# A change to a kernel

A Trainium2 kernel in Tile. Each change is traced through the code before it is run; then its result is given, and at the end why.

## The inputs

From the reference program:

~~~python
D_MODEL = 1024
BATCH = 1
SEQ = 512
DEPTH = 2
GRID_W = 64
CTX_LEN = 256
HEAD_DIM = 64
ATTN_DIM = D_MODEL // 2
N_Q_HEADS = ATTN_DIM // HEAD_DIM
N_KV_HEADS = N_Q_HEADS // 4
Q_PER_KV = N_Q_HEADS // N_KV_HEADS
KV_DIM = N_KV_HEADS * HEAD_DIM
GMLP_DIM = D_MODEL - ATTN_DIM
GMLP_GROUP_DIM = 128
N_GMLP_GROUPS = GMLP_DIM // GMLP_GROUP_DIM
CHUNK = 128
MIX_DIM = ATTN_DIM + GMLP_DIM
IN_DIM = ATTN_DIM + 2 * KV_DIM + 2 * GMLP_DIM
FF_DIM = 4 * D_MODEL
Q_BLOCK = 128
ROPE_THETA = 10000.0
EPS = 1e-6
N_MOD = 6
kernel_name = "hybrid_gmlp_gqa_prefix_dit"
_drawn_inputs = setup_inputs
def setup_inputs(seed: int = 0) -> dict:
    key = jax.random.key(seed)
    ks = jax.random.split(key, 17)
    f32 = jnp.float32
    nrm = lambda k, shape, s: (jax.random.normal(k, shape, f32) * s)
    gain = lambda k, shape: 1.0 + 0.02 * jax.random.normal(k, shape, f32)
    return {
        "x": nrm(ks[0], (BATCH, SEQ, D_MODEL), 1.0),
        "c": nrm(ks[1], (BATCH, D_MODEL), 1.0),
        "ctx": nrm(ks[2], (BATCH, CTX_LEN, D_MODEL), 1.0),
        "c_ctx": nrm(ks[3], (D_MODEL,), 1.0),
        "w_mod": nrm(ks[4], (DEPTH, D_MODEL, N_MOD * D_MODEL), D_MODEL ** -0.5),
        "b_mod": nrm(ks[5], (DEPTH, N_MOD * D_MODEL), 0.02),
        "norm1_g": gain(ks[6], (DEPTH, D_MODEL)),
        "w_in": nrm(ks[7], (DEPTH, D_MODEL, IN_DIM), D_MODEL ** -0.5),
        "q_norm_g": gain(ks[8], (DEPTH, HEAD_DIM)),
        "k_norm_g": gain(ks[9], (DEPTH, HEAD_DIM)),
        "gmlp_norm_g": gain(ks[10], (DEPTH, GMLP_DIM)),
        "w_spatial": nrm(ks[11], (DEPTH, N_GMLP_GROUPS, CHUNK, CHUNK), CHUNK ** -0.5),
        "b_spatial": gain(ks[12], (DEPTH, N_GMLP_GROUPS, CHUNK)),
        "w_out": nrm(ks[13], (DEPTH, MIX_DIM, D_MODEL), MIX_DIM ** -0.5),
        "norm2_g": gain(ks[14], (DEPTH, D_MODEL)),
        "w_ff1": nrm(ks[15], (DEPTH, D_MODEL, FF_DIM), D_MODEL ** -0.5),
        "w_ff2": nrm(ks[16], (DEPTH, FF_DIM, D_MODEL), FF_DIM ** -0.5),
    }
def setup_inputs(seed=0):
    import zlib
    import numpy as np
    out = dict(_drawn_inputs(seed))
    spreads = {}
    factors = {'ctx': 3.367,
     'norm1_g': 4.145,
     'q_norm_g': 8.0,
     'k_norm_g': 8.0,
     'gmlp_norm_g': 7.095,
     'b_spatial': 7.271,
     'norm2_g': 2.863}
    for name, (base, spread) in spreads.items():
        noise = np.random.default_rng([zlib.crc32(name.encode()), seed]).standard_normal(out[name].shape)
        drawn = base * np.exp(spread * noise) if base else spread * noise
        out[name] = __import__('jax').numpy.asarray(drawn.astype(out[name].dtype))
    for name, factor in factors.items():
        out[name] = (out[name] * factor).astype(out[name].dtype)
    return out
~~~

## The kernel

This version passes the check below. Parts that the changes do not touch are left out, as marked.

~~~python
from contextlib import ExitStack, nullcontext
import numpy as np
import concourse.bass as bass
import concourse.tile as tile
from concourse import mybir
from concourse._compat import with_exitstack
F32 = mybir.dt.float32
F32R = mybir.dt.float32r
I32 = mybir.dt.int32
AF = mybir.ActivationFunctionType
ALU = mybir.AluOpType
AX = mybir.AxisListType
D = 1024
KT = 8
SEQ = 512
CTX = 256
T = SEQ + CTX
DEPTH = 2
HD = 64
EPS = 1e-6
GELU_A = 0.044715
GELU_S = GELU_A * float(np.sqrt(2.0 / np.pi))
PK1 = {"c": (0, 8), "cc": (8, 16), "bmod": (16, 112), "ng": (112, 144), "gn": (144, 152), "ident": (152, 280), "sel": (280, 312)}
PK2 = {"qg": (0, 64), "kg": (64, 128), "bs": (128, 640)}
LATE = (3, None)
PAR = {"KF": 1, "XO": 1, "MS": 3, "KB": 6, "S0": 200.0, "S2": 1.0, "BK": 1, "CS": 0, "S1": 2400.0, "NS": 2, "CX": 0,
       "FM0": 'DA', "FM1": '', "FC": 7, "MP": [0, 1], "YC": [0, 1], "YK": [0], "RM": {}, "WP": ['out1', 'out0'],
       "QP": [1], "R1": [1], "R2": [1], "SK": [0], "VG": [], "VL": [0], "LP": {}, "SQ": 0, "CL": 0, "MQ": 0,
       "FG0": [[0, 1], [2, 3]], "FG1": [[0, 1], [2], [3]], "QK0": 10000.0, "QK1": 9300.0, "TURN0": 3600.0,
       "TURN1": 5800.0, "G0": 13600.0, "G1": 22100.0, "T0": 6600.0, "T1": 7000.0, "TC": 1000.0, "PV0": 3100.0,
       "PV1": 9800.0, "NC": 21600.0, "REL": 4100.0, "MV": 260.0, "NP": 14, "P0": 1600.0, "P1": 3400.0, "PC": 1300.0,
       "N001": 3500.0, "N010": 1800.0, "N011": 2000.0, "N101": 2600.0, "N110": 2000.0, "N111": 3900.0}
def once(fn):
    left = [fn]
    return lambda: left.pop()() if left else None
class Flow:
    def __init__(self):
        self.vt = 0.0
        self.todo = []
        self.n = 0
        self.fillers = []
        self.busy = False
    def defer(self, delay, fn):
        self.n += 1
        self.todo.append((self.vt + delay, self.n, fn))
        self.todo.sort(key=lambda e: e[:2])
    def tick(self, ns=0.0):
        self.vt += ns
        if self.busy:
            return
        self.busy = True
        while self.todo and self.todo[0][0] <= self.vt:
            self.todo.pop(0)[2]()
        self.busy = False
    def fill(self, until):
        while self.vt < until:
            if not self.fillers:
                nxt = min([until] + [e[0] for e in self.todo])
                self.vt = max(self.vt, nxt)
            else:
                try:
                    if next(self.fillers[0]) == "wait":
                        nxt = min([until] + [e[0] for e in self.todo])
                        self.vt = max(self.vt, nxt)
                except StopIteration:
                    self.fillers.pop(0)
            self.tick()
    def fill0(self, until):
        while self.vt < until:
            self.vt = max(self.vt, min([until] + [e[0] for e in self.todo]))
            self.tick()
    def step(self):
        while self.fillers:
            try:
                if next(self.fillers[0]) != "wait":
                    break
                return
            except StopIteration:
                self.fillers.pop(0)
        self.tick()
    def drain(self):
        while self.todo:
            self.fill(self.todo[0][0] + 1e-6)
    def run_fillers(self):
        while self.fillers:
            self.fill(self.vt + 1.0)
FILL0 = "mmoooooooomomom.mom.mom.mom.mo.oo"
EARLY = [f"A{i}" for i in range(7, 3, -1)] + [f"B{i}" for i in range(7)] + ["C0", "C1"] + [f"A{i}" for i in range(7, 3, -1)]
PLAN = (("w0", "w1", "x0", "kv", "A0", "u2", "A1", "A2", "x1", "B0", "B1", "B2"),
        ("u0", "u3", "A0", "A1", "kv", "u1", "u2", "B0", "B1"))
def block_order():
    o = []
    mod = lambda j: [("mod", 0, j, kb) for kb in range(0, 4, 1 if j < 4 else 2)]
    tok = lambda l, g: [("tok", l, g, kb) for kb in range(2)]
    for l in range(DEPTH):
        if l == 0:
            o += mod(0) + mod(2) + tok(0, 0)[:1] + mod(1) + mod(3) + [("ctx",)] * (not PAR["XO"]) + tok(0, 0)[1:] + [("ctx",)] * PAR["XO"]
        else:
            o += tok(l, 0)
        for s in PLAN[l]:
            if s[0] in "uw":
                o.append(("u", l, int(s[1])))
            elif s in ("A0", "B0"):
                o += tok(l, 3 if s == "A0" else 4)
        o += tok(l, 1) + tok(l, 2)
        if LATE[l] is not None:
            o.append(("u", l, LATE[l]))
        if l == 0:
            o += mod(4) + mod(5)
            rest = mod(6) + mod(7) + mod(8) + mod(9) + mod(10) + mod(11)
            n = 0
            for c in FILL0:
                if c == "m":
                    o.append(rest.pop(0))
                elif c == "o":
                    if n % 4 == 0:
                        o.append(("out", 0, 0, n // 4))
                    n += 1
            o += rest
        else:
            o += [("out", l, 0, nb) for nb in range(4)]
        o += [("out", l, 1, nb) for nb in range(4)]
        o += [("ff1", l, m) for m in range(4)]
        for ch in range(8):
            if ch < 7:
                o.append(("ff1", l, ch * 4 + 4))
            o += [("ff2", l, ch, nb) for nb in range(4)]
            if ch < 7:
                o += [("ff1", l, ch * 4 + 4 + i) for i in range(1, 4)]
    return o
@with_exitstack
def trunk(ctx: ExitStack, tc: tile.TileContext, xT, pk1, pk2, rope, wsT, w_mod, w_tok, w_u, w_out, w_ff1, w_ff2, outT):
    nc = tc.nc
    vec, act, pe, pool_e = nc.vector, nc.scalar, nc.tensor, nc.gpsimd
    fl = Flow()
    const = ctx.enter_context(tc.tile_pool(name="const", bufs=1))
    units = ctx.enter_context(tc.tile_pool(name="units", bufs=1))
    ring = ctx.enter_context(tc.tile_pool(name="ring", bufs=1))
    tmp = ctx.enter_context(tc.tile_pool(name="tmp", bufs=1))
    psum = ctx.enter_context(tc.tile_pool(name="psum", bufs=1, space=bass.MemoryType.PSUM))
    seq = [0]
    def nm(s):
        seq[0] += 1
        return f"{s}_{seq[0]}"
    def unit(tag, shape, dt=F32R):
        return units.tile(shape, dt, tag=tag, name=nm(tag))
    def tw(shape, dt=F32):
        return tmp.tile(shape, dt, tag="w", name=nm("w"), bufs=3)
    def tsm(shape, dt=F32):
        return tmp.tile(shape, dt, tag="s", name=nm("s"), bufs=3)
    def tk(shape, dt=F32R):
        return tmp.tile(shape, dt, tag="k", name=nm("k"), bufs=1)
    def small(n, dt=F32, tag="m", bufs=9):
        return tmp.tile([128, n], dt, tag=tag, name=nm(tag), bufs=bufs)
    def pa():
        return psum.tile([128, 1024], F32, tag="a", name=nm("pa"), bufs=2)
    def pb(shape=(128, 512)):
        return psum.tile(list(shape), F32, tag="b", name=nm("pb"), bufs=2)
    def pt(shape=(128, 512)):
        return psum.tile(list(shape), F32, tag="t", name=nm("pt"), bufs=2)
    def mm(out, a, b, start, stop, n):
        pe.matmul(out, a, b, start=start, stop=stop)
        fl.vt += max(n / 2.4, 113.0) + 3.0
    def split(hi, lo, src, eng=None):
        act.copy(hi, src)
        (eng or vec).tensor_tensor(out=lo, in0=src, in1=hi.bitcast(F32), op=ALU.subtract)
    order = block_order()
    dram = {"mod": w_mod, "tok": w_tok, "u": w_u, "out": w_out, "ff1": w_ff1, "ff2": w_ff2}
    state = {"pos": 0, "live": 0, "freed": 0}
    ready = []
    RING = 4
    held = []
    def convert():
        if held:
            split(*held.pop(0))
    def pump():
        while state["live"] < RING and state["pos"] < len(order):
            key = order[state["pos"]]
            if key == ("ctx",):
                for i in range(4):
                    nc.sync.dma_start(X[i][:, :, SEQ:T], xT[i][:, :, SEQ:T])
                state["pos"] += 1
                continue
            src = dram[key[0]]
            for i in key[1:]:
                src = src[i]
            early = EARLY[state["pos"]] if state["pos"] < len(EARLY) else None
            if early:
                raw = unit(early, [128, 1024], F32)
            elif key[0] == "mod":
                two = [ring.tile([128, 1024], F32, tag=t, name=nm(t), bufs=RING) for t in ("hi", "lo")]
                for i in range(2):
                    nc.sync.dma_start(two[i], w_mod[0, key[2], key[3] + i])
                ready.append((key, *two))
                state["pos"] += 1
                state["live"] += 1
                continue
            else:
                raw = ring.tile([128, 1024], F32, tag="raw", name=nm("raw"), bufs=2)
            nc.sync.dma_start(raw, src)
            if key[0] == "mod":
                ready.append((key, raw, None))
                state["pos"] += 1
                continue
            hi = ring.tile([128, 1024], F32R, tag="hi", name=nm("hi"), bufs=RING)
            lo = ring.tile([128, 1024], F32R, tag="lo", name=nm("lo"), bufs=RING)
            if held is None:
                split(hi, lo, raw, pool_e if "%s%d" % key[:2] in PAR["WP"] else vec)
            else:
                held.append((hi, lo, raw))
            ready.append((key, hi, lo))
            state["pos"] += 1
            state["live"] += 1
    def settle():
        state["live"] -= state["freed"]
        state["freed"] = 0
        pump()
    def take(*key):
        if not ready:
            settle()
        k, hi, lo = ready.pop(0)
        assert k == key, (k, key)
        return hi, lo
    def release(n=1):
        state["freed"] += n
        fl.defer(PAR["REL"], settle)
    def rsqrt(v, n, l=0):
        if l:
            y = small(n)
            pool_e.tensor_tensor(out=y, in0=v, in1=mhalf[:, 0:n], op=ALU.pow)
            return y
        yi = small(n, I32)
        vec.tensor_scalar(yi, v.bitcast(I32), -0.5, 1595932665.0, op0=ALU.mult, op1=ALU.add)
        y = yi.bitcast(F32)
        t, r = small(n), small(n)
        vec.tensor_tensor(out=t, in0=y, in1=y, op=ALU.mult)
        vec.scalar_tensor_tensor(out=t, in0=t, scalar=-0.703952253, in1=v, op0=ALU.mult, op1=ALU.mult)
        vec.scalar_tensor_tensor(out=y, in0=t, scalar=1.681914091, in1=y, op0=ALU.add, op1=ALU.mult)
        vec.tensor_tensor(out=t, in0=y, in1=y, op=ALU.mult)
        vec.tensor_tensor(out=r, in0=t, in1=v, op=ALU.mult)
        vec.tensor_scalar(t, r, 0.375, -1.25, op0=ALU.mult, op1=ALU.add)
        vec.tensor_tensor(out=t, in0=t, in1=r, op=ALU.mult)
        vec.scalar_tensor_tensor(out=y, in0=t, scalar=1.875, in1=y, op0=ALU.add, op1=ALU.mult)
        return y
    c1 = const.tile([128, 312], F32, name="c1")
    nc.sync.dma_start(c1, pk1)
    P1 = lambda k: c1[:, PK1[k][0]:PK1[k][1]]
    ident = P1("ident")
    ones = const.tile([128, 128], F32, name="ones")
    pool_e.memset(ones, 1.0)
    mhalf = const.tile([128, 8], F32, name="mhalf")
    pool_e.memset(mhalf, -0.5)
    X = [unit(f"X{i}", [128, 2, T], F32) for i in range(4)]
# ... lines 254 to 256 left out
    sc = const.tile([128, 8, 2], F32, name="silu")
    cin = c1[:, 0:16].rearrange("p (c k) -> p k c", c=2)
    act.activation(sc, cin, AF.Tanh, scale=0.5)
    vec.scalar_tensor_tensor(out=sc, in0=sc, scalar=1.0, in1=cin, op0=ALU.add, op1=ALU.mult)
    vec.tensor_scalar_mul(sc, sc, 0.5)
    S32 = const.tile([128, 8, 32], F32, name="S32")
    vec.tensor_copy(S32.rearrange("p k (r c) -> p k r c", c=2), sc.unsqueeze(2).broadcast_to([128, 8, 16, 2]))
    modT = [const.tile([128, 48, 2], F32, name=f"modT{l}") for l in range(DEPTH)]
    Amod = [[const.tile([128, 8, 2], F32, name=f"A{l}{w}") for w in range(2)] for l in range(DEPTH)]
    def mod_chunk(l, j, lag=1200.0):
        ps = pb()
        ns = PAR["NS"] if j < 4 else 4
        rows = ns * 32
        for kb in range(0, 4, ns // 2):
# ... lines 271 to 282 left out
        def fin():
            p4 = pt((128, 4, 2))
            for a in range(4):
                pe.matmul(p4[a * 32:a * 32 + 32], P1("sel")[0:rows], tr[0:rows].rearrange("p (m a i) -> p a m i", m=4, a=4)[:, a, :, 0:2], start=True, stop=True)
            mod_store(l, j, p4)
# ... lines 288 to 292 left out
    def mod_wide(l):
        raw = tk([128, 2, 512], F32)
        def load(i):
            j, k = divmod(i, KT)
            if j < 12:
                (nc.gpsimd if PAR["MQ"] else nc.sync).dma_start(raw[:, k % 2, :], w_mod[l, j, k // 2][:, (k % 2) * 512:(k % 2) * 512 + 512])
        load(0)
        for j in range(12):
# ... lines 301 to 332 left out
            if nc_ == 1:
                yield
    def mod_store(l, j, src, nc_=2):
        b0 = PK1["bmod"][0] + l * 48 + j * 4
        vec.tensor_tensor(out=modT[l][:, j * 4:j * 4 + 4, 0:nc_], in0=src, in1=c1[:, b0:b0 + 4].unsqueeze(2).broadcast_to([128, 4, nc_]), op=ALU.add)
        if j // 2 in (1, 4):
            w, k0 = (0 if j // 2 == 1 else 1), (j % 2) * 4
            g0 = PK1["ng"][0] + (l * 2 + w) * 8 + k0
            vec.scalar_tensor_tensor(out=Amod[l][w][:, k0:k0 + 4, 0:nc_], in0=modT[l][:, j * 4:j * 4 + 4, 0:nc_], scalar=1.0,
                                     in1=c1[:, g0:g0 + 4].unsqueeze(2).broadcast_to([128, 4, nc_]), op0=ALU.add, op1=ALU.mult)
    cx = kv0 = None
    ET = mybir.EngineType
    EN = {"D": ET.DVE, "P": ET.PE, "A": ET.Activation, "G": ET.Pool}
    def region(name):
        e = PAR["RM"].get(name, "")
        return tc.manual_schedule(engines={EN[c] for c in e}) if e else nullcontext()
    def run(gen):
        for _ in gen:
            fl.tick()
    class Norm:
        def __init__(self, l, w, off, n, cond):
            self.l, self.w, self.off, self.n, self.cond = l, w, off, n, cond
            self.acc = None
            self.tagn = 1 << (2 * l + w)
        def step(self, k):
            off, n = self.off, self.n
            if k == 0:
                tg = "acc0" if off == 0 else "acc1"
                self.acc = tmp.tile([128, n], F32, tag=tg, name=nm(tg), bufs=1)
                act.activation(self.acc, xk(0)[:, off:off + n], AF.Square)
                return
            sq = (tw if self is cx and PAR['SQ'] else tsm)([128, n])
            act.activation(sq, xk(k)[:, off:off + n], AF.Square)
            eng = pool_e if k < 7 and PAR["NP"] & self.tagn or self is cx else vec
            eng.tensor_tensor(out=self.acc, in0=self.acc, in1=sq, op=ALU.add)
# ... lines 368 to 382 left out
        def diag(self, r):
            nt = self.n // 128
            self.dg = tw([128, nt, 128])
            vec.tensor_copy(self.dg, r.unsqueeze(2).broadcast_to([128, nt, 128]))
        def bcast(self):
            self.bc = pt()
            for t in range(self.n // 128):
                pe.transpose(self.bc[:, t * 128:t * 128 + 128], self.dg[:, t, :], ident)
        def apply(self, h, ks=range(KT), between=None):
            l, w, off, n, cond = self.l, self.w, self.off, self.n, self.cond
            B = lambda k: modT[l][:, w * 24 + k, cond:cond + 1]
            def low(k, t):
                (pool_e if k % 2 < PAR['LP'].get('%d%d%d' % (l, w, off // 256), 0) else vec).scalar_tensor_tensor(out=h[k][:, 1, off:off + n], in0=t, scalar=B(k), in1=h[k][:, 0, off:off + n].bitcast(F32), op0=ALU.add, op1=ALU.subtract)
            last = None
            for k in ks:
                t = tsm([128, n])
                vec.scalar_tensor_tensor(out=t, in0=xk(k)[:, off:off + n], scalar=Amod[l][w][:, k, cond:cond + 1], in1=self.bc[:, 0:n], op0=ALU.mult, op1=ALU.mult)
                act.activation(h[k][:, 0, off:off + n], t, AF.Identity, bias=B(k))
                if last:
                    low(*last)
# ... lines 403 to 406 left out
        def finish_later(self, h, d1=None):
            def one():
                self.sums()
                fl.defer(d1 or PAR["N1%d%d" % (self.l, self.w)], two)
            def two():
                self.bcast()
                self.apply(h)
            fl.defer(PAR["N0%d%d" % (self.l, self.w)], one)
    class TokProj:
        def __init__(self, l, grp, h, npair, sink):
            self.h, self.npair, self.sink, self.left = h, npair, sink, npair
            self.key = ("tok", l, grp)
            self.wb = {}
            self.early = PAR["BK"] == 1 and kv0 is None
        def passes(self, k):
            if k // 4 not in self.wb:
                self.wb[k // 4] = take(*self.key, k // 4)
            hi, lo = self.wb[k // 4]
            c = slice((k % 4) * 256, (k % 4 + 1) * 256)
            hk = self.h[k]
            return lambda ts: ((hk[:, 0, ts], hi[:, c]), (hk[:, 0, ts], lo[:, c]), (hk[:, 1, ts], hi[:, c]))
        def bank(self, tp):
            ps = (pt if self.early else pb)((128, 2, 256))
            self.left -= 1
            for t in range(2):
                ts = slice((tp * 2 + t) * 128, (tp * 2 + t + 1) * 128)
                for k in range(KT):
                    for i, (a, b) in enumerate(self.passes(k)(ts)):
                        mm(ps[:, t, :], a, b, k == 0 and i == 0, k == KT - 1 and i == 2, 256)
                    if k % 4 == 3:
                        if self.left == 0 and t == 1:
                            release()
                        fl.tick()
            self.sink(tp, ps)
            fl.tick()
        def wide(self, ks=range(KT)):
            if 0 in ks:
                self.left -= 2
                self.ps = [pa().rearrange("p (t n) -> p t n", t=2) for _ in range(2)]
            for k in ks:
                for t in range(4):
                    ts = slice(t * 128, t * 128 + 128)
                    for i, (a, b) in enumerate(self.passes(k)(ts)):
                        mm(self.ps[t // 2][:, t % 2, 0:256], a, b, k == 0 and i == 0, k == KT - 1 and i == 2, 256)
                fl.tick()
            if KT - 1 in ks:
                for tp in range(2):
                    self.sink(tp, self.ps[tp][:, :, 0:256])
    DENSE = {0: ((0, 384), (384, 384)), 1: ((0, 512),)}
    def fm_mms(dst, pairs, off, n):
        tot, i = 3 * len(pairs), 0
        for whi, wlo, rhi, rlo in pairs:
            for a, b in ((whi, rhi), (whi, rlo), (wlo, rhi)):
                mm(dst, a, b[:, off:off + n], i == 0, i == tot - 1, n)
                i += 1
    def w8(wb, R):
        whi, wlo = wb
        return [(whi[:, k * 128:k * 128 + 128], wlo[:, k * 128:k * 128 + 128], R[k][:, 0, :], R[k][:, 1, :]) for k in range(KT)]
    def w4(wb, m, R):
        whi, wlo = wb
        o = (m % 2) * 128
        return [(whi[:, k * 256 + o:k * 256 + o + 128], wlo[:, k * 256 + o:k * 256 + o + 128], R[k][:, 0, :], R[k][:, 1, :]) for k in range(4)]
    def consts(l):
        k2 = const.tile([128, 640], F32, tag="k2", name=nm("k2"))
        nc.scalar.dma_start(k2, pk2[l])
        P2 = lambda k: k2[:, PK2[k][0]:PK2[k][1]]
        cs = tw([128, 2, 4, 32])
        nc.scalar.dma_start(cs, rope)
        G = const.tile([128, 2, 2, 4, 64], F32, tag="G", name=nm("G"))
# ... lines 476 to 482 left out
        wr = ring.tile([128, 512], F32, tag="raw", name=nm("raw"), bufs=2)
        nc.sync.dma_start(wr, wsT[l])
        ws = const.tile([128, 2, 512], F32R, tag="ws", name=nm("ws"))
        split(ws[:, 0, :], ws[:, 1, :], wr)
        vec.tensor_scalar_mul(P2("bs"), P2("bs"), 0.5)
        gnh = const.tile([128, 4], F32, tag="gnh", name=nm("gnh"))
# ... lines 489 to 491 left out
    def layer(l, h, nxt, K, kv=None, kv0=0):
        last = l == DEPTH - 1
        TQ = SEQ if last else T
        NP = TQ // 256
        dense = DENSE[l]
        nd, dn = len(dense), dense[0][1]
        P2, G, ws, gnh = K
        kA = unit("B0", [128, 2, T])
        kB = unit("B1", [128, 2, T])
        V = unit("B2", [128, 6, 2, 128])
        Q = []
        def qk(ps4, tp, nh, which):
            sq = tsm([128, 2, nh, 64])
            act.activation(sq, ps4, AF.Square)
            ss = small(2 * nh)
            vec.tensor_reduce(out=ss.rearrange("p (a b) -> p a b", b=nh), in_=sq, axis=AX.X, op=ALU.add)
            t1 = tw([128, 2, nh, 64])
            if tp < 2:
                bcast = lambda a: a.unsqueeze(2).broadcast_to([128, 2, nh, a.shape[-1]])
                vec.tensor_tensor(out=t1, in0=ps4, in1=bcast(G[:, which, 0, tp * 2:tp * 2 + 2, :]), op=ALU.mult)
                t2 = tsm([128, 2, nh, 64])
                for hf in range(2):
                    o, i = slice(hf * 32, hf * 32 + 32), slice(32 - hf * 32, 64 - hf * 32)
                    vec.tensor_tensor(out=t2[:, :, :, o], in0=ps4[:, :, :, i], in1=bcast(G[:, which, 1, tp * 2:tp * 2 + 2, o]), op=ALU.mult)
                (pool_e if l in PAR['R1'] else vec).tensor_tensor(out=t1, in0=t1, in1=t2, op=ALU.add)
            else:
                g = P2(("qg", "kg")[which]).unsqueeze(1).unsqueeze(1).broadcast_to([128, 2, nh, 64])
                vec.tensor_tensor(out=t1, in0=ps4, in1=g, op=ALU.mult)
            vec.tensor_scalar(ss, ss, 1.0 / HD, EPS, op0=ALU.mult, op1=ALU.add)
            r = rsqrt(ss, 2 * nh, l)
            (pool_e if l in PAR['R2'] else vec).tensor_tensor(out=t1, in0=t1, in1=r.rearrange("p (a b) -> p a b", b=nh).unsqueeze(3).broadcast_to([128, 2, nh, 64]), op=ALU.mult)
            return t1
        def stack(t1, nh, which):
            stk = tk([128, 2, nh, 192 if which else 128])
            act.copy(stk[:, :, :, 0:64], t1)
            (pool_e if l in PAR['SK'] else vec).tensor_tensor(out=stk[:, :, :, 64:128], in0=t1, in1=stk[:, :, :, 0:64].bitcast(F32), op=ALU.subtract)
            if which:
                act.copy(stk[:, :, :, 128:192], t1)
            return stk
        def turn(stk, tp, plan):
            for dst, hs in plan:
                p = pt()
                for i, (hh, c0) in enumerate(hs):
                    for t in range(2):
                        o = i * 256 + t * 128
                        pe.transpose(p[:, o:o + 128], stk[:, t, hh, c0:c0 + 128].bitcast(F32), ident)
                act.copy(dst[:, :, tp * 256:tp * 256 + 256], p.rearrange("p (h t) -> p h t", h=2))
            fl.vt += 110.0 * 4 * len(plan)
        turns = []
        def turned(t1, nh, which, tp, plan):
            late = []
            @once
            def one():
                stk = stack(t1, nh, which)
                late.append(once(lambda: turn(stk, tp, plan)))
                fl.defer(PAR["TURN%d" % l], late[0])
            def all_of_it():
                one()
                late[0]()
            turns.append(all_of_it)
            fl.defer(PAR["QK%d" % l], one)
        def sink_kv(tp, ps):
            t1 = qk(ps[:, :, 0:128].rearrange("p t (h d) -> p t h d", d=64), tp, 2, 1)
            vps = ps[:, :, 128:256].rearrange("p t (h d) -> p t h d", d=64)
            vd = V[:, tp * 2:tp * 2 + 2]
            act.copy(vd[:, :, :, 0:64], vps)
            vec.tensor_tensor(out=vd[:, :, :, 64:128], in0=vps, in1=vd[:, :, :, 0:64].bitcast(F32), op=ALU.subtract)
            turned(t1, 2, 1, tp, [(kA, [(0, 0), (1, 0)]), (kB, [(0, 64), (1, 64)])])
        def sink_q(grp):
            def f(tp, ps):
                if tp == 0:
                    for f_ in mixes if grp else ():
                        f_()
                    if not grp:
                        for f_ in mixes[0:NP]:
                            f_()
                        for g in range(2):
                            split_gm(g, f"G{g}", pool_e)
                    Q.extend(unit(f"B{3 + grp * 2 + i}", [128, 2, T]) for i in range(2))
                t1 = qk(ps.rearrange("p t (h d) -> p t h d", d=64), tp, 4, 0)
                turned(t1, 4, 0, tp, [(Q[grp * 2 + i], [(2 * i, 0), (2 * i + 1, 0)]) for i in range(2)])
            return f
        if kv is None:
            kv = TokProj(l, 0, h, 3, None)
        kv.sink = sink_kv
        with region('kv%d' % l):
            kv.wide(range(kv0, KT))
        U = [unit(f"C{i}", [128, 2, T], F32) for i in range(2)]
        def gelu2(dst, src, shape):
            t = tsm(shape)
            act.activation(t, src, AF.Square)
            vec.scalar_tensor_tensor(out=t, in0=t, scalar=1.0 / GELU_A, in1=src, op0=ALU.add, op1=ALU.mult)
            act.activation(t, t, AF.Tanh, scale=GELU_S)
            if dst is None:
                dst = t
            vec.scalar_tensor_tensor(out=dst, in0=t, scalar=1.0, in1=src, op0=ALU.add, op1=ALU.mult)
            return dst
        upart = {}
        def u_part(m, part):
            off, n = ((0, SEQ), (SEQ, CTX))[part]
            if part == 0:
                upart[m] = take("u", l, m)
            ps = (pt if PAR["BK"] == 2 and m and not part else pb)()[:, 0:n]
            fm_mms(ps, w8(upart[m], h), off, n)
            if part:
                release()
            fl.tick()
            gelu2(U[m // 2][:, m % 2, off:off + n], ps, [128, n])
        def u_tile(m):
            wb = take("u", l, m)
            ps = pb() if nd == 1 and m < 2 else pa()
            for i, (off, n) in enumerate(dense):
                fm_mms(ps[:, i * 512:i * 512 + n], w8(wb, h), off, n)
                if i == nd - 1:
                    release()
                fl.tick()
                u, src = U[m // 2][:, m % 2, off:off + n], ps[:, i * 512:i * 512 + n]
                if m == LATE[l]:
                    v = gelu2(None, src, [128, n])
                    pool_e.tensor_tensor(out=u, in0=v, in1=u, op=ALU.mult)
                else:
                    gelu2(u, src, [128, n])
        mixes = []
        def sink_g(gp):
            def f(tp, ps):
                v = gelu2(None, ps.rearrange("p t n -> p (t n)"), [128, 512])
                st = small(24, tag="bn", bufs=2).rearrange("p (a b) -> p a b", b=6)
                mv = small(8, tag="mv", bufs=2).rearrange("p (a b) -> p a b", b=2)
                for i in range(4):
                    vec.bn_stats(out=st[:, i, :], in_=v[:, i * 128:i * 128 + 128])
                    vec.bn_aggr(out=mv[:, i, :], in_=st[:, i, :])
                ve = small(4)
                vec.tensor_scalar(ve, mv[:, :, 1], 4 * EPS, None, op0=ALU.add)
                r = rsqrt(ve, 4, l)
                for i in range(4):
                    (pool_e if l in PAR['VG'] else vec).tensor_scalar(v[:, i * 128:i * 128 + 128], v[:, i * 128:i * 128 + 128], mv[:, i, 0:1], r[:, i:i + 1], op0=ALU.subtract, op1=ALU.mult)
                if len(mixes) > 1:
                    mixes[-2]()
                vg = unit(("B5", "B6")[len(mixes) % 2], [128, 2, 512])
                split(vg[:, 0, :], vg[:, 1, :], v, pool_e if l in PAR['VL'] else vec)
                @once
                def mixing():
                    mx = pt((128, 2, 256))
                    for g in range(2):
                        for t in range(2):
                            c = slice(t * 256 + g * 128, t * 256 + g * 128 + 128)
                            w = slice((gp * 2 + g) * 128, (gp * 2 + g) * 128 + 128)
                            for i, (a, b) in enumerate(((0, 0), (0, 1), (1, 0))):
                                mm(mx[:, g, t * 128:t * 128 + 128], vg[:, a, c], ws[:, b, w], i == 0, i == 2, 128)
                    u = U[gp][:, :, tp * 256:tp * 256 + 256]
                    e = tsm([128, 2, 256])
                    for g in range(2):
                        G_ = gp * 2 + g
                        to = u if G_ == LATE[l] else e
                        vec.scalar_tensor_tensor(out=to[:, g, :].rearrange("p (t q) -> p t q", t=2), in0=mx[:, g, :].rearrange("p (t q) -> p t q", t=2),
                                                 scalar=gnh[:, G_:G_ + 1], in1=P2("bs")[:, G_ * 128:G_ * 128 + 128].unsqueeze(1).broadcast_to([128, 2, 128]),
                                                 op0=ALU.mult, op1=ALU.add)
                    gs = [g for g in range(2) if gp * 2 + g != LATE[l]]
                    gs = slice(gs[0], gs[-1] + 1)
                    pool_e.tensor_tensor(out=u[:, gs], in0=e[:, gs], in1=u[:, gs], op=ALU.mult)
                mixes.append(mixing)
                fl.defer(PAR["G%d" % l], mixing)
            return f
        GM = []
        def split_gm(g, home, eng):
            gm = unit(home, [128, 2, T])
            src = U[g // 2][:, g % 2, 0:TQ]
            act.copy(gm[:, 0, 0:TQ], src)
            eng.tensor_tensor(out=gm[:, 1, 0:TQ], in0=src, in1=gm[:, 0, 0:TQ].bitcast(F32), op=ALU.subtract)
            GM.append(gm)
        with region('proj%d' % l):
            gproj = {}
            for s in PLAN[l]:
                if s[0] == "u":
                    u_tile(int(s[1]))
                elif s[0] in "wx":
                    u_part(int(s[1]), "wx".index(s[0]))
                elif s == "kv":
                    kv.bank(2)
                else:
                    gp = "AB".index(s[0])
                    if s[1] == "0":
                        gproj[gp] = TokProj(l, 3 + gp, h, NP, sink_g(gp))
                    gproj[gp].bank(int(s[1]))
        with region('q%d' % l):
            for g in range(2):
                qp = TokProj(l, 1 + g, h, NP, sink_q(g))
                for tp in range(NP):
                    qp.bank(tp)
            if LATE[l] is not None:
                u_tile(LATE[l])
        def make_gm():
            for g in range(2, 4):
                split_gm(g, f"A{g}", pool_e if g > 2 or l == 0 else vec)
        def gate(i, m, off, n, src):
            for a, b, cond in ((0, SEQ, 0), (SEQ, T, 1)):
                s, e = max(a, off), min(b, off + n)
                if s < e:
                    xs = xk(m)[:, s:e]
                    vec.scalar_tensor_tensor(out=xs, in0=src[:, s - off:e - off], scalar=modT[l][:, i * 8 + m, cond:cond + 1], in1=xs, op0=ALU.mult, op1=ALU.add)
        def proj4(keys, R, i, passes, bank, post=None, gates=None):
            wbs = {}
            for pi, parts in enumerate(passes):
                while gates and not gates[pi]():
                    yield "wait"
                for m in range(8):
                    if m // 2 not in wbs:
                        wbs[m // 2] = take(*keys, m // 2)
                    for q, (off, n) in enumerate(parts):
                        if bank == "b":
                            dst = pb()[:, 0:n]
                        else:
                            if q == 0:
                                banks = [pb(), pt()] if m % 3 == 2 else (lambda p: [p[:, 0:512], p[:, 512:1024]])(pa())
                            dst = banks[q][:, 0:n]
                        fm_mms(dst, w4(wbs[m // 2], m, R), off, n)
# ... lines 708 to 714 left out
        def attn_tile(j, blk, hh, qt, st):
# ... lines 716 to 751 left out
            def third():
                if hh == 0:
                    st["mix"] = tmp.tile([128, 256], F32, tag="mix", name=nm("mix"), bufs=1)
# ... lines 755 to 758 left out
                for kt in range(nkt):
                    for s in (pth, ptl):
                        mm(o[:, 0:256], V[:, koff // 128 + kt, kvh, :], s[:, kt, :], n == 0, n == 2 * nkt - 1, 256)
                        n += 1
                if hh == 1:
# ... lines 764 to 766 left out
                t = tmp.tile([64, 256], F32, tag="pv", name=nm("pv"), bufs=1)
                act.copy(t, o[64:128, 0:256])
                vec.tensor_tensor(out=mix[hh * 64:hh * 64 + 64, :], in0=o[0:64, 0:256], in1=t, op=ALU.add)
                if hh == 1:
                    vec.tensor_tensor(out=mix, in0=o[:, 256:512], in1=mix, op=ALU.mult)
                    b = slice(blk * 256, blk * 256 + 256)
                    split(Q[j][:, 0, b], Q[j][:, 1, b], mix, pool_e if l in PAR['QP'] else vec)
                    done[ctxq] += 1
            fl.defer(PAR["T%d" % l] if not ctxq else PAR["TC"], second)
        def attention(blks, period):
            goal = fl.vt
            for j in range(4):
                for f in turns[0:3 + NP * (1 + j // 2)]:
                    f()
                for blk in blks:
                    st = {}
                    for hh in range(2):
                        for qt in range(2):
                            attn_tile(j, blk, hh, qt, st)
                            fl.tick()
                            if last:
                                goal += period
                                fl.fill(goal)
                            else:
                                goal = max(goal, fl.vt) + period
                                fl.step()
                                fl.fill0(goal)
        def gm_out():
            make_gm()
            yield from proj4(("out", l, 0), GM, 2, [dense], "b")
        def mods(js):
            for j in js:
                yield from mod_chunk(0, j)
        def mixed(a, b):
            for c in FILL0:
                if c == ".":
                    yield "wait"
                else:
                    next(a if c == "o" else b)
                    yield
            yield from a
            yield from b
# ... lines 809 to 815 left out
        h2, held = [], []
        def finish2(nr):
            if not h2:
                h2.extend(unit(f"A{k}", [128, 2, T]) for k in range(8))
            nr.finish_later(h2)
        def outpost(m, off):
            nr = n2[off]
            nr.step(m)
            if m == 7:
                if done[0] == 8:
                    finish2(nr)
                else:
                    held.append(nr)
        fl.fillers = [gm_out(), proj4(("out", l, 1), Q, 2, [[p[0:2]] for p in order2], "b", outpost, gates)]
# ... lines 830 to 841 left out
        H = {}
        def relu2(m, src, off, n):
            hd = H[m]
            r = tw([128] + list(src.shape[1:]))
            act.activation(r, src, AF.Relu)
            hi = hd[:, 0, off:off + n]
            lo = hd[:, 1, off:off + n]
            if len(src.shape) == 3:
                hi, lo = (a.rearrange("p (a b) -> p a b", a=src.shape[1]) for a in (hi, lo))
            act.activation(hi, r, AF.Square)
            vec.tensor_tensor(out=r, in0=r, in1=r, op=ALU.mult)
            vec.tensor_tensor(out=lo, in0=r, in1=hi.bitcast(F32), op=ALU.subtract)
# ... lines 854 to 893 left out
        def more(n=1):
            for _ in range(n):
                if wide is not None:
                    next(wide, None)
        def steady(chs):
            for ch in chs:
# ... lines 900 to 902 left out
                R = [H.pop(ch * 4 + kk) for kk in range(4)]
# ... lines 904 to 911 left out
                    def post(m, off):
                        nr = n1[off]
                        nr.step(m)
                        if m == 7:
                            if not nxt:
                                nxt.extend(unit(f"A{k}", [128, 2, T]) for k in range(8))
                            nr.finish_later(nxt, None if off == 0 else PAR["NC"])
# ... lines 919 to 926 left out
        ET = mybir.EngineType
        eng = {"": (), "D": {ET.DVE}, "PD": {ET.PE, ET.DVE}, "P": {ET.PE}, "DQ": {ET.DVE, ET.Pool}, "DA": {ET.DVE, ET.Activation}, "DAG": {ET.DVE, ET.Activation, ET.Pool}, "A": {ET.Activation}, "AG": {ET.Activation, ET.Pool}, "DG": {ET.DVE, ET.Pool}, "G": {ET.Pool}, "PDA":{ET.PE, ET.DVE, ET.Activation}}[PAR["FM%d" % l]]
# ... lines 929 to 972 left out
    ET = mybir.EngineType
    MSS = {1: {ET.PE}, 2: {ET.PE, ET.Activation}, 3: {ET.PE, ET.DVE}, 4: {ET.PE, ET.DVE, ET.Activation}}
# ... lines 975 to 981 left out
    held = None
# ... lines 983 to 987 left out
_ORDER = ["xT", "pk1", "pk2", "rope", "wsT", "w_mod", "w_tok", "w_u", "w_out", "w_ff1", "w_ff2"]
def _layout(x, c, ctx, c_ctx, w_mod, b_mod, norm1_g, w_in, q_norm_g, k_norm_g, gmlp_norm_g, w_spatial, b_spatial,
            w_out, norm2_g, w_ff1, w_ff2):
    A = lambda a: np.asarray(a)
    C = np.ascontiguousarray
    f = np.float32
    L = DEPTH
    o = {}
    xt = np.concatenate([A(x)[0].T, A(ctx)[0].T], axis=1)
    o["xT"] = C(xt.reshape(4, 2, 128, T).transpose(0, 2, 1, 3))
    col = lambda v: A(v).reshape(-1, 128).T
    ng = np.stack([A(norm1_g), A(norm2_g)], 1)
    o["pk1"] = C(np.concatenate([col(A(c)[0]), col(c_ctx), col(b_mod), col(ng), col(gmlp_norm_g), np.eye(128, dtype=f), np.tile(np.eye(32, dtype=f), (4, 1))], axis=1))
    perm = np.arange(64).reshape(2, 2, 16).transpose(1, 0, 2).reshape(64)
    rows = lambda a: np.broadcast_to(a[:, None, :], (L, 128, a.shape[-1]))
    o["pk2"] = C(np.concatenate([rows(A(q_norm_g)[:, perm]), rows(A(k_norm_g)[:, perm]), rows(A(b_spatial).reshape(L, 512))], axis=2))
    r = np.repeat(np.arange(SEQ // 64, dtype=f), 64)
    cl = np.tile(np.arange(64, dtype=f), SEQ // 64)
    inv = (10000.0 ** (-np.arange(16, dtype=f) / 16)).astype(f)
    ang = np.stack([r[:, None] * inv, cl[:, None] * inv], axis=1).astype(f).reshape(4, 128, 32)
    o["rope"] = C(np.stack([np.cos(ang), np.sin(ang)]).astype(f).transpose(2, 0, 1, 3))
    o["wsT"] = C(A(w_spatial).transpose(0, 3, 1, 2).reshape(L, 128, 512))
    o["w_mod"] = C(A(w_mod).reshape(L, 4, 2, 128, 12, 512).transpose(0, 4, 1, 3, 2, 5).reshape(L, 12, 4, 128, 1024))
    w = A(w_in)
    wq = w[:, :, 0:512].reshape(L, D, 8, 64)[..., perm].reshape(L, D, 512)
    wk = w[:, :, 512:640].reshape(L, D, 2, 64)[..., perm].reshape(L, D, 128)
    wt = np.concatenate([wk, w[:, :, 640:768], wq, w[:, :, 1280:1792]], axis=2)
    o["w_tok"] = C(wt.reshape(L, 2, 4, 128, 5, 256).transpose(0, 4, 1, 3, 2, 5).reshape(L, 5, 2, 128, 1024))
    o["w_u"] = C(w[:, :, 768:1280].reshape(L, 8, 128, 4, 128).transpose(0, 3, 2, 1, 4).reshape(L, 4, 128, 1024))
    wo = A(w_out).reshape(L, 2, 4, 128, 4, 256).transpose(0, 1, 4, 3, 2, 5).reshape(L, 2, 4, 128, 1024)
    o["w_out"] = C(wo[:, ::-1])
    o["w_ff1"] = C(A(w_ff1).reshape(L, 8, 128, 32, 128).transpose(0, 3, 2, 1, 4).reshape(L, 32, 128, 1024))
    o["w_ff2"] = C(A(w_ff2).reshape(L, 8, 4, 128, 4, 256).transpose(0, 1, 4, 3, 2, 5).reshape(L, 8, 4, 128, 1024))
    return o
def kernel(**inputs):
    import concourse.bacc as _bacc
# ... lines 1024 to 1027 left out
    for name in _ORDER:
        a = lay[name]
        arrays[f"in_{name}"] = a
        args.append(nc.dram_tensor(f"in_{name}", a.shape, mybir.dt.from_np(a.dtype), kind="ExternalInput").ap())
    out = nc.dram_tensor("out_T", (8, 128, SEQ), F32, kind="ExternalOutput").ap()
    with tile.TileContext(nc) as tc:
        trunk(tc, *args, out)
    r = _run(nc, [arrays], core_ids=[0])
    o = np.asarray(r.results[0]["out_T"]).reshape(D, SEQ)
    return np.ascontiguousarray(o.T)[None]
~~~

## The check

Each version is built for the chip and then run in the instruction-level simulator with its race detector on. The run must end, and the outputs must be finite and agree with the reference within bounds. A version can fail by a data race, a semaphore race, a deadlock, NaN or inf, wrong values, a read of memory that it has not written, or a refusal by the build. The simulator fills memory that was never written with NaN and refuses most reads of bytes that still belong to an earlier tile. Tile gives a tile its slot at its first write; tiles of one tag take their slots in the order in which the code first writes them, while other ready work may be reordered; a deadlock over slots is found when the kernel is built.

## Change 1, to the kernel above

~~~diff
--- before.py
+++ after.py
@@ -28,7 +28,7 @@
        "QP": [1], "R1": [1], "R2": [1], "SK": [0], "VG": [], "VL": [0], "LP": {}, "SQ": 0, "CL": 0, "MQ": 0,
        "FG0": [[0, 1], [2, 3]], "FG1": [[0, 1], [2], [3]], "QK0": 10000.0, "QK1": 9300.0, "TURN0": 3600.0,
        "TURN1": 5800.0, "G0": 13600.0, "G1": 22100.0, "T0": 6600.0, "T1": 7000.0, "TC": 1000.0, "PV0": 3100.0,
-       "PV1": 9800.0, "NC": 21600.0, "REL": 4100.0, "MV": 260.0, "NP": 14, "P0": 1600.0, "P1": 3400.0, "PC": 1300.0,
+       "PV1": 9800.0, "NC": 12000.0, "REL": 4100.0, "MV": 260.0, "NP": 14, "P0": 1600.0, "P1": 3400.0, "PC": 1300.0,
        "N001": 3500.0, "N010": 1800.0, "N011": 2000.0, "N101": 2600.0, "N110": 2000.0, "N111": 3900.0}
 def once(fn):
     left = [fn]
@@ -86,12 +86,12 @@
             self.fill(self.vt + 1.0)
 FILL0 = "mmoooooooomomom.mom.mom.mom.mo.oo"
 EARLY = [f"A{i}" for i in range(7, 3, -1)] + [f"B{i}" for i in range(7)] + ["C0", "C1"] + [f"A{i}" for i in range(7, 3, -1)]
-PLAN = (("w0", "w1", "x0", "kv", "A0", "u2", "A1", "A2", "x1", "B0", "B1", "B2"),
-        ("u0", "u3", "A0", "A1", "kv", "u1", "u2", "B0", "B1"))
+PLAN = (("w0", "w1", "x0", "kv", "x1", "G0", "u2", "G1", "G2"),
+        ("u0", "u3", "u1", "kv", "G0", "u2", "G1"))
 def block_order():
     o = []
     mod = lambda j: [("mod", 0, j, kb) for kb in range(0, 4, 1 if j < 4 else 2)]
-    tok = lambda l, g: [("tok", l, g, kb) for kb in range(2)]
+    tok = lambda l, g: [("tok", l, b) for b in ((0, 1), (2, 3, 4, 5), (6, 7, 8, 9))[g]]
     for l in range(DEPTH):
         if l == 0:
             o += mod(0) + mod(2) + tok(0, 0)[:1] + mod(1) + mod(3) + [("ctx",)] * (not PAR["XO"]) + tok(0, 0)[1:] + [("ctx",)] * PAR["XO"]
@@ -100,9 +100,9 @@
         for s in PLAN[l]:
             if s[0] in "uw":
                 o.append(("u", l, int(s[1])))
-            elif s in ("A0", "B0"):
-                o += tok(l, 3 if s == "A0" else 4)
-        o += tok(l, 1) + tok(l, 2)
+            elif s == "G0":
+                o += tok(l, 2)
+        o += tok(l, 1)
         if LATE[l] is not None:
             o.append(("u", l, LATE[l]))
         if l == 0:
@@ -168,7 +168,7 @@
     dram = {"mod": w_mod, "tok": w_tok, "u": w_u, "out": w_out, "ff1": w_ff1, "ff2": w_ff2}
     state = {"pos": 0, "live": 0, "freed": 0}
     ready = []
-    RING = 4
+    RING = 5
     held = []
     def convert():
         if held:
@@ -415,7 +415,7 @@
     class TokProj:
         def __init__(self, l, grp, h, npair, sink):
             self.h, self.npair, self.sink, self.left = h, npair, sink, npair
-            self.key = ("tok", l, grp)
+            self.key = ("tok", l)
             self.wb = {}
             self.early = PAR["BK"] == 1 and kv0 is None
         def passes(self, k):
@@ -452,6 +452,28 @@
             if KT - 1 in ks:
                 for tp in range(2):
                     self.sink(tp, self.ps[tp][:, :, 0:256])
+    class TokWide:
+        def __init__(self, l, b0, h, npair, sink):
+            self.l, self.b0, self.h, self.npair, self.sink = l, b0, h, npair, sink
+            self.wb = []
+        def bank(self, tp):
+            ps = pa().rearrange("p (t n) -> p t n", t=2)
+            for kb in range(4):
+                if tp == 0:
+                    self.wb.append(take("tok", self.l, self.b0 + kb))
+                hi, lo = self.wb[kb]
+                for t in range(2):
+                    ts = slice((tp * 2 + t) * 128, (tp * 2 + t + 1) * 128)
+                    for k2 in range(2):
+                        k = kb * 2 + k2
+                        hk, c = self.h[k], slice(k2 * 512, k2 * 512 + 512)
+                        for i, (a, b) in enumerate(((hk[:, 0, ts], hi[:, c]), (hk[:, 0, ts], lo[:, c]), (hk[:, 1, ts], hi[:, c]))):
+                            mm(ps[:, t, :], a, b, k == 0 and i == 0, k == KT - 1 and i == 2, 512)
+                    if t and tp == self.npair - 1:
+                        release()
+                    fl.tick()
+            self.sink(tp, ps)
+            fl.tick()
     DENSE = {0: ((0, 384), (384, 384)), 1: ((0, 512),)}
     def fm_mms(dst, pairs, off, n):
         tot, i = 3 * len(pairs), 0
@@ -538,7 +560,7 @@
                 act.copy(dst[:, :, tp * 256:tp * 256 + 256], p.rearrange("p (h t) -> p h t", h=2))
             fl.vt += 110.0 * 4 * len(plan)
         turns = []
-        def turned(t1, nh, which, tp, plan):
+        def turned(t1, nh, which, tp, plan, need=0):
             late = []
             @once
             def one():
@@ -548,7 +570,7 @@
             def all_of_it():
                 one()
                 late[0]()
-            turns.append(all_of_it)
+            turns.append((need, all_of_it))
             fl.defer(PAR["QK%d" % l], one)
         def sink_kv(tp, ps):
             t1 = qk(ps[:, :, 0:128].rearrange("p t (h d) -> p t h d", d=64), tp, 2, 1)
@@ -557,20 +579,14 @@
             act.copy(vd[:, :, :, 0:64], vps)
             vec.tensor_tensor(out=vd[:, :, :, 64:128], in0=vps, in1=vd[:, :, :, 0:64].bitcast(F32), op=ALU.subtract)
             turned(t1, 2, 1, tp, [(kA, [(0, 0), (1, 0)]), (kB, [(0, 64), (1, 64)])])
-        def sink_q(grp):
-            def f(tp, ps):
-                if tp == 0:
-                    for f_ in mixes if grp else ():
-                        f_()
-                    if not grp:
-                        for f_ in mixes[0:NP]:
-                            f_()
-                        for g in range(2):
-                            split_gm(g, f"G{g}", pool_e)
-                    Q.extend(unit(f"B{3 + grp * 2 + i}", [128, 2, T]) for i in range(2))
-                t1 = qk(ps.rearrange("p t (h d) -> p t h d", d=64), tp, 4, 0)
-                turned(t1, 4, 0, tp, [(Q[grp * 2 + i], [(2 * i, 0), (2 * i + 1, 0)]) for i in range(2)])
-            return f
+        def sink_q(tp, ps):
+            if tp == 0:
+                for f_ in mixes:
+                    f_()
+                Q.extend(unit(f"B{3 + i}", [128, 2, T]) for i in range(4))
+            for grp in range(2):
+                t1 = qk(ps[:, :, grp * 256:grp * 256 + 256].rearrange("p t (h d) -> p t h d", d=64), tp, 4, 0)
+                turned(t1, 4, 0, tp, [(Q[grp * 2 + i], [(2 * i, 0), (2 * i + 1, 0)]) for i in range(2)], grp)
         if kv is None:
             kv = TokProj(l, 0, h, 3, None)
         kv.sink = sink_kv
@@ -612,9 +628,9 @@
                 else:
                     gelu2(u, src, [128, n])
         mixes = []
-        def sink_g(gp):
-            def f(tp, ps):
-                v = gelu2(None, ps.rearrange("p t n -> p (t n)"), [128, 512])
+        def sink_g(gp, tp, v):
+            if True:
+                v = v.rearrange("p t n -> p (t n)")
                 st = small(24, tag="bn", bufs=2).rearrange("p (a b) -> p a b", b=6)
                 mv = small(8, tag="mv", bufs=2).rearrange("p (a b) -> p a b", b=2)
                 for i in range(4):
@@ -625,9 +641,9 @@
                 r = rsqrt(ve, 4, l)
                 for i in range(4):
                     (pool_e if l in PAR['VG'] else vec).tensor_scalar(v[:, i * 128:i * 128 + 128], v[:, i * 128:i * 128 + 128], mv[:, i, 0:1], r[:, i:i + 1], op0=ALU.subtract, op1=ALU.mult)
-                if len(mixes) > 1:
-                    mixes[-2]()
-                vg = unit(("B5", "B6")[len(mixes) % 2], [128, 2, 512])
+                if len(mixes) > 3:
+                    mixes[-4]()
+                vg = unit(f"B{3 + len(mixes) % 4}", [128, 2, 512])
                 split(vg[:, 0, :], vg[:, 1, :], v, pool_e if l in PAR['VL'] else vec)
                 @once
                 def mixing():
@@ -651,16 +667,12 @@
                     pool_e.tensor_tensor(out=u[:, gs], in0=e[:, gs], in1=u[:, gs], op=ALU.mult)
                 mixes.append(mixing)
                 fl.defer(PAR["G%d" % l], mixing)
-            return f
-        GM = []
-        def split_gm(g, home, eng):
-            gm = unit(home, [128, 2, T])
-            src = U[g // 2][:, g % 2, 0:TQ]
-            act.copy(gm[:, 0, 0:TQ], src)
-            eng.tensor_tensor(out=gm[:, 1, 0:TQ], in0=src, in1=gm[:, 0, 0:TQ].bitcast(F32), op=ALU.subtract)
-            GM.append(gm)
+        def sink_gates(tp, ps):
+            vs = [gelu2(None, ps[:, :, gp * 256:gp * 256 + 256], [128, 2, 256]) for gp in range(2)]
+            for gp in range(2):
+                sink_g(gp, tp, vs[gp])
         with region('proj%d' % l):
-            gproj = {}
+            gproj = TokWide(l, 6, h, NP, sink_gates)
             for s in PLAN[l]:
                 if s[0] == "u":
                     u_tile(int(s[1]))
@@ -669,20 +681,21 @@
                 elif s == "kv":
                     kv.bank(2)
                 else:
-                    gp = "AB".index(s[0])
-                    if s[1] == "0":
-                        gproj[gp] = TokProj(l, 3 + gp, h, NP, sink_g(gp))
-                    gproj[gp].bank(int(s[1]))
+                    gproj.bank(int(s[1]))
         with region('q%d' % l):
-            for g in range(2):
-                qp = TokProj(l, 1 + g, h, NP, sink_q(g))
-                for tp in range(NP):
-                    qp.bank(tp)
+            qp = TokWide(l, 2, h, NP, sink_q)
+            for tp in range(NP):
+                qp.bank(tp)
             if LATE[l] is not None:
                 u_tile(LATE[l])
+        GM = []
         def make_gm():
-            for g in range(2, 4):
-                split_gm(g, f"A{g}", pool_e if g > 2 or l == 0 else vec)
+            for g in range(4):
+                gm = unit(f"A{g}", [128, 2, T])
+                src = U[g // 2][:, g % 2, 0:TQ]
+                act.copy(gm[:, 0, 0:TQ], src)
+                (pool_e if g > 1 else vec).tensor_tensor(out=gm[:, 1, 0:TQ], in0=src, in1=gm[:, 0, 0:TQ].bitcast(F32), op=ALU.subtract)
+                GM.append(gm)
         def gate(i, m, off, n, src):
             for a, b, cond in ((0, SEQ, 0), (SEQ, T, 1)):
                 s, e = max(a, off), min(b, off + n)
@@ -776,8 +789,9 @@
         def attention(blks, period):
             goal = fl.vt
             for j in range(4):
-                for f in turns[0:3 + NP * (1 + j // 2)]:
-                    f()
+                for need, f in turns:
+                    if need <= j // 2:
+                        f()
                 for blk in blks:
                     st = {}
                     for hh in range(2):
@@ -1012,7 +1026,8 @@
     wq = w[:, :, 0:512].reshape(L, D, 8, 64)[..., perm].reshape(L, D, 512)
     wk = w[:, :, 512:640].reshape(L, D, 2, 64)[..., perm].reshape(L, D, 128)
     wt = np.concatenate([wk, w[:, :, 640:768], wq, w[:, :, 1280:1792]], axis=2)
-    o["w_tok"] = C(wt.reshape(L, 2, 4, 128, 5, 256).transpose(0, 4, 1, 3, 2, 5).reshape(L, 5, 2, 128, 1024))
+    rows2 = lambda a, n: a.reshape(L, D // 128 // n, n, 128, a.shape[-1]).transpose(0, 1, 3, 2, 4).reshape(L, D // 128 // n, 128, 1024)
+    o["w_tok"] = C(np.concatenate([rows2(wt[:, :, 0:256], 4), rows2(wt[:, :, 256:768], 2), rows2(wt[:, :, 768:1280], 2)], axis=1))
     o["w_u"] = C(w[:, :, 768:1280].reshape(L, 8, 128, 4, 128).transpose(0, 3, 2, 1, 4).reshape(L, 4, 128, 1024))
     wo = A(w_out).reshape(L, 2, 4, 128, 4, 256).transpose(0, 1, 4, 3, 2, 5).reshape(L, 2, 4, 128, 1024)
     o["w_out"] = C(wo[:, ::-1])
~~~

### Trace

1. The diff, hunk by hunk.
 - `NC` 21600 → 12000: a delay for `finish_later`.
 - `PLAN`, `tok`, `block_order`: the gate projection becomes `G0..G2`, token blocks are numbered 0–9, and q and gate have four blocks each.
 - `RING` 4 → 5: tags `hi` and `lo`.
 - `TokProj.key`; new `TokWide` on PSUM tag `a`, N=512.
 - `turned` gains `need`; `turns` holds pairs.
 - `sink_q` handles both query groups per bank; Q in `B3..B6`.
 - `sink_g`/`sink_gates`: two gate values per bank, `vg` rotates over `B3..B6`.
 - `make_gm` puts all four GM tiles in `A0..A3`; `G0`/`G1` unit tags go.
 - `attention` selects turns by `need <= j // 2`.
 - `w_tok` layout becomes [L, 10, 128, 1024].

2. Layout. Per layer `rows2(.., 4)` gives 2 blocks of 4×256 columns, and each `rows2(.., 2)` gives 4 blocks of 2×512, so 2+4+4 = 10. `TokProj.passes` slices (k%4)*256 in block k//4; `TokWide` slices k2*512 in block kb with k = 2kb+k2. Query is blocks 2–5, gates 6–9, as in `TokWide(l, 2, ...)` and `TokWide(l, 6, ...)`. Indices agree.

3. Take order. Layer 0 queues u0, u1, tok 6–9, u2, tok 2–5, u3. The code takes u0 (`w0`), u1 (`w1`), 6–9 (first `G0` bank), u2, 2–5, u3. Layer 1 queues u0, u3, u1, 6–9, u2, 2–5, and takes the same. The assert in `take` holds. Four gate blocks stay live across u2, so five are needed; RING is 5.

4. Space. `hi` and `lo` grow by 2 × 4096 = 8192 bytes per partition. The two dropped tiles [128, 2, 768] give back 2 × 6144 = 12288. Net shrinkage. How the start phase drains `held` with a fifth block is in left-out lines.

5. PSUM. `pa()` is two banks; each t writes its own 512 fp32, one bank, with start at k=0 and stop at k=7. The Trainium skill limits a matmul output to one bank of 512 fp32, which is kept. Tags a, b, t use 4+2+2 = 8 banks.

6. Gates. Can `vg` be overwritten before its mixing? At the fifth, `len(mixes)` is 4, slot B3, and `mixes[-4]()` is mix 0, which read B3. The sixth matches mix 1 and B4. `sink_q` runs every mix before making Q in `B3..B6`. Tag `s` holds v0, v1 and the mixing's `e`: three slots of three. Closed by those lines.

7. Does a mixing of gp 1 read u2 too early? Layer 0: u2 takes 48 × 163 = 7824 model ns, under `G0` = 13600. Layer 1: 24 × 216 ≈ 5190, under `G1` = 22100, with no forced mix before `sink_q`. u2 is written first.

8. GM in `A0..A3`: the last printed reader of h is `u_tile(LATE[l])`, before `make_gm`. Whether the left-out part of `attn_tile` uses A0 or A1 cannot be seen.

9. Now tag `k`: `tk` has bufs=1, and `stack` takes it. One q bank costs 48 × 216.3 ≈ 10384 model ns with ticks at about 2596, 5192, 7788, 10384. Each sink defers two stacks, for groups 0 and 1.

10. Layer 0 from the sink of tp 0 (t=0): the stacks run at 10384 (QK0 10000), their turns are due 13984 and run at the next tick. The tp 1 stacks run at about 20770 or slightly later, because turns add 880 each; turns are due 3600 after. `u_tile(3)` then ticks after 3912 and 7824, so those turns are written before attention. Only the tp 2 stacks can remain. The forced group 0 tp 2 stack then finds every earlier stack already turned. Layer 0 is ordered.

11. Layer 1 has NP=2 and `LATE[1]` None. From the sink of tp 0: QK1 = 9300, so the 7788 tick does nothing and the 10384 tick runs both, writing stack(g0,tp0) and then stack(g1,tp0). Their turns are deferred by TURN1 = 5800, to about 16184. The tp 1 sink follows at 10384 and defers its stacks to about 19684. The q loop ends there.

12. `attention` at j=0 runs `for need, f in turns: if need <= j // 2: f()`, so only need 0. For g0,tp0: `one` is spent, `late[0]` writes turn(g0,tp0). g1,tp0 has need 1 and is skipped. For g0,tp1: `one()` writes stack(g0,tp1), then `late[0]()` writes turn(g0,tp1). No tick lies in this loop; turn(g1,tp0) comes only after it.

13. Is that merely a delay that reordering can absorb? The single `k` slot goes stk(g0,tp0), stk(g1,tp0), stk(g0,tp1) in code order. stk(g0,tp1) cannot be written until stk(g1,tp0) is free, which needs turn(g1,tp0)'s transposes. Those write `p = pt()` tiles of tag `t`. Turn(g0,tp1)'s two `pt()` tiles come earlier in code, so they must be first written earlier, and that write is a transpose of stk(g0,tp1). The circle: stk(g0,tp1) ← turn(g1,tp0) ← first write of turn(g0,tp1)'s `pt` ← stk(g0,tp1). Moving independent PE work forward does not break it, since the tag order holds.

14. Did the old order have this? It forced `turns[0:3 + NP * (1 + j // 2)]`, a prefix of the order in which they were stacked: all group 0 banks preceded group 1. Interleaving groups per bank creates the skip. The kv pair stacked together by `wide` is turned in stacking order, so it does not circle.

15. Could left-out lines between the q loop and attention advance the model clock by 5800 and write turn(g1,tp0) first? The lines before `h2` and after `fl.fillers` are unseen; the printed ones add nothing. The forcing loop exists because turns may be pending there.

16. Weighing: layout, take order, banks and gate slots close. The layer 1 cycle over tags `k` and `t` follows from code order on any schedule, and is found when slots are assigned at build, before any value is computed. The forecast is a deadlock; the doubt left is the unseen lines before attention.

Verdict before the run: it deadlocks (chance of passing: 19 in 100).

### Result

The version deadlocked.

~~~text
DeadlockException: Deadlock detected!
Tile k_1695_9845 (needed by I-9846, InstTensorCopy from kernel.py::548) is waiting for a slot of tag 'k' of pool 'tmp' (bufs=1); all of that tag's slots are held by k_1682_9802.
Tile pa_1728_9970 (needed by I-9971, InstMatmult from kernel.py::162) is waiting for a slot of tag 'a' of pool 'psum' (bufs=2); all of that tag's slots are held by pa_1709_9900, pa_1718_9940.
Tile w_1711_9907 (needed by I-9909, InstActivation from kernel.py::743) is waiting for a slot of tag 'w' of pool 'tmp' (bufs=3); all of that tag's slots are held by w_1685_9809, w_1690_9823, w_1700_9867.
Tile hi_1803_10263 (needed by I-10265, InstTensorCopy from kernel.py::165) is waiting for a slot of tag 'hi' of pool 'ring' (bufs=5); all of that tag's slots are held by hi_1673_9771, hi_1676_9777, hi_1679_9795, hi_1735_9999, hi_1767_10124.
Tile raw_2086_11458 (needed by I-11459, InstDMACopy from kernel.py::200) is waiting for a slot of tag 'raw' of pool 'ring' (bufs=2); all of that tag's slots are held by raw_1802_10261, raw_1834_10390.
If the tiles on a line above must be live at the same time, raise bufs= for their tag or give some of them another tag.
  line 1048, in kernel: with tile.TileContext(nc) as tc:
~~~

## Trying a fix

Steps 11 to 13 already found this fault: k_1695_9845, waiting at I-9846, is stack(g0,tp1), and k_1682_9802 holds the only `k` slot as stack(g1,tp0), whose turn the `need` test skipped. The repair must force the turns in stacking order; doing so at j=0 also frees the second-bank value w_1690_9823 before attention asks for w_1711_9907.

~~~diff
--- before.py
+++ after.py
@@ -790,7 +790,6 @@
             goal = fl.vt
             for j in range(4):
-                for need, f in turns:
-                    if need <= j // 2:
-                        f()
+                for _, f in turns:
+                    f()
                 for blk in blks:
                     st = {}
~~~

Each skipped group 1 turn now precedes the next group 0 stack, so tags `k` and `t` advance in the same order. All four Q tiles exist from the first q bank, so early group 1 turns have their destinations, and the `w` tiles of the q banks are read before attention. No slot is added. The doubts left are whether left-out attention lines use A0 or A1, and how the start drains a fifth ring block. Chance of passing: 77 in 100.

The patched version passed the check.

The pass confirms that turning the stacks in stacking order removes the deadlock and that no later check objects; the patched version was not run on a chip. It cures the fault. It gives up leaving the group 1 turns unforced until j=2, and `need` stays unused. "must force the turns in stacking order" is too strong: a second `k` slot is another place to mend, untested here. The doubts about A0, A1 and the start were guesses at left-out lines.

## Why change 1 failed

The rule is the check's own: tiles of one tag are first written in the order in which the code writes them, and a tile gets its slot at that first write. A forced flush over a one-slot tag that passes over a tile already written and then writes the next one therefore makes that write wait for the readers of the passed tile, which come later in the code. It deadlocks when those readers in turn need a slot that Tile must first give to the work of the next tile, as here in tag `t`. Before the change, all group 0 banks were stacked before group 1, and `turns[0:3 + NP * (1 + j // 2)]` forced a prefix of that order. The link through tag `t` is inferred, since the message names no `t` tile.

On a chip. The build stops while the instructions are being ordered, so no program exists and nothing reaches a chip.

The trace in hindsight. The forecast was right, and steps 11 to 13 decided it. Step 9 is false where it says "ticks at about 2596, 5192, 7788, 10384": `fl.tick()` stands inside `for t in range(2)`, so a bank ticks eight times before its sink, every 6 × 216.3 ≈ 1298 model ns. The last tick before 10384 comes at 9086, which is still under 9300, so both stacks run at 10384 as step 11 has it. Step 15's doubt is settled against an unseen advance of the clock: the deadlock occurred with those lines in place. The patched version passed with the left-out lines of steps 4 and 8 unchanged, so neither the fifth ring block nor GM in `A0..A3` hid a second fault that the check finds.

To carry over. When a change reorders producers that share a bufs=1 tag, list the order in which tiles are first written and the order in which any forced flush reads them; a flush that skips an already written tile and then writes the next one can close a circle.
